# Query sum-of-squares path in the dilated attention layer: split float32r reductions replaced by column-tiled fp32 matmuls, with the constant table relaid

A Trainium2 kernel in Tile, reviewed for correctness before it was run.

## The reference

~~~python
import jax, jax.numpy as jnp
from jax import lax
import numpy as np
D_MODEL = 1024
BATCH = 1
SEQ = 512
DEPTH = 2
N_MIXERS = 2
RMS_EPS = 1e-6
L2_EPS = 1e-6
GDN_HEADS = 8
GDN_DK = 128
GDN_DV = 128
GDN_CONV = 4
GDN_CHUNK = 64
GDN_QK_WIDTH = GDN_HEADS * GDN_DK
GDN_V_WIDTH = GDN_HEADS * GDN_DV
GDN_IN_WIDTH = 2 * GDN_QK_WIDTH + 2 * GDN_V_WIDTH + 2 * GDN_HEADS
DIL_GROUPS = ((128, 1), (512, 4), (2048, 16))
N_DIL_GROUPS = 3
DIL_HEADS_PER_GROUP = 8
DIL_HEAD_DIM = 64
DIL_TOTAL_HEADS = N_DIL_GROUPS * DIL_HEADS_PER_GROUP
DIL_IN_WIDTH = 3 * DIL_TOTAL_HEADS * DIL_HEAD_DIM
DIL_OUT_WIDTH = DIL_HEADS_PER_GROUP * DIL_HEAD_DIM
ALIBI_MAX_BIAS = 8.0
FFN_HIDDEN = -(-8 * D_MODEL // (3 * 256)) * 256
kernel_name = "hybrid_gdn_dilated_swa_swiglu"
def _rmsnorm(x, w):
    xf = x.astype(jnp.float32)
    y = xf * lax.rsqrt(jnp.mean(xf * xf, axis=-1, keepdims=True) + RMS_EPS)
    return (y * w.astype(jnp.float32)).astype(x.dtype)
def _l2norm(x):
    xf = x.astype(jnp.float32)
    return xf * lax.rsqrt(jnp.sum(xf * xf, axis=-1, keepdims=True) + L2_EPS)
def _causal_depthwise_conv(x, w):
    c = x.shape[-1]
    return lax.conv_general_dilated(
        x, w[:, None, :].astype(x.dtype), window_strides=(1,),
        padding=[(w.shape[0] - 1, 0)], dimension_numbers=("NWC", "WIO", "NWC"),
        feature_group_count=c)
def _chunk_gated_delta_rule(q, k, v, g, beta):
    b, s, h, dk = q.shape
    dv = v.shape[-1]
    c = GDN_CHUNK
    nc = s // c
    def chunks(t):
        return t.reshape(b, nc, c, h, -1).transpose(0, 3, 1, 2, 4)
    q, k, v = chunks(q), chunks(k), chunks(v)
    g = g.reshape(b, nc, c, h).transpose(0, 3, 1, 2)
    beta = beta.reshape(b, nc, c, h).transpose(0, 3, 1, 2)
    gc = jnp.cumsum(g, axis=-1)
    idx = jnp.arange(c)
    causal = idx[:, None] >= idx[None, :]
    strict = idx[:, None] > idx[None, :]
    decay = jnp.exp(jnp.where(causal, gc[..., :, None] - gc[..., None, :], -jnp.inf))
    kk = jnp.einsum("bhncd,bhnmd->bhncm", k, k)
    a_mat = jnp.where(strict, kk * beta[..., :, None] * decay, 0.0) + jnp.eye(c, dtype=jnp.float32)
    rhs = jnp.concatenate([v * beta[..., None], k * (beta * jnp.exp(gc))[..., None]], axis=-1)
    sol = lax.linalg.triangular_solve(a_mat, rhs, left_side=True, lower=True, unit_diagonal=True)
    u, w = sol[..., :dv], sol[..., dv:]
    qk = jnp.einsum("bhncd,bhnmd->bhncm", q, k) * decay
    q_dec = q * jnp.exp(gc)[..., None]
    k_tail = k * jnp.exp(gc[..., -1:] - gc)[..., None]
    c_dec = jnp.exp(gc[..., -1])
    xs = (jnp.moveaxis(qk, 2, 0), jnp.moveaxis(q_dec, 2, 0), jnp.moveaxis(k_tail, 2, 0),
          jnp.moveaxis(u, 2, 0), jnp.moveaxis(w, 2, 0), jnp.moveaxis(c_dec, 2, 0))
    def step(state, inp):
        qk_c, qd_c, kt_c, u_c, w_c, cd_c = inp
        v_new = u_c - jnp.einsum("bhck,bhkv->bhcv", w_c, state)
        o_c = (jnp.einsum("bhck,bhkv->bhcv", qd_c, state)
               + jnp.einsum("bhcm,bhmv->bhcv", qk_c, v_new))
        state = state * cd_c[..., None, None] + jnp.einsum("bhck,bhcv->bhkv", kt_c, v_new)
        return state, o_c
    s0 = jnp.zeros((b, h, dk, dv), jnp.float32)
    _, o = lax.scan(step, s0, xs)
    return o.transpose(1, 0, 3, 2, 4).reshape(b, s, h, dv)
def _gated_deltanet(h, w_in, conv_w, a_log, dt_bias, norm_w, w_out):
    b, s, _ = h.shape
    proj = h @ w_in
    n_qkv = 2 * GDN_QK_WIDTH + GDN_V_WIDTH
    qkv = jax.nn.silu(_causal_depthwise_conv(proj[..., :n_qkv], conv_w))
    z = proj[..., n_qkv:n_qkv + GDN_V_WIDTH].reshape(b, s, GDN_HEADS, GDN_DV)
    a = proj[..., n_qkv + GDN_V_WIDTH:n_qkv + GDN_V_WIDTH + GDN_HEADS].astype(jnp.float32)
    bb = proj[..., n_qkv + GDN_V_WIDTH + GDN_HEADS:].astype(jnp.float32)
    q = _l2norm(qkv[..., :GDN_QK_WIDTH].reshape(b, s, GDN_HEADS, GDN_DK)) * (GDN_DK ** -0.5)
    k = _l2norm(qkv[..., GDN_QK_WIDTH:2 * GDN_QK_WIDTH].reshape(b, s, GDN_HEADS, GDN_DK))
    v = qkv[..., 2 * GDN_QK_WIDTH:].reshape(b, s, GDN_HEADS, GDN_DV).astype(jnp.float32)
    beta = jax.nn.sigmoid(bb)
    g = -jnp.exp(a_log.astype(jnp.float32)) * jax.nn.softplus(a + dt_bias.astype(jnp.float32))
    o = _chunk_gated_delta_rule(q, k, v, g, beta)
    o = o * lax.rsqrt(jnp.mean(o * o, axis=-1, keepdims=True) + RMS_EPS)
    o = o * norm_w.astype(jnp.float32) * jax.nn.silu(z.astype(jnp.float32))
    return o.astype(h.dtype).reshape(b, s, GDN_V_WIDTH) @ w_out
def _dilated_group_attention(q, k, v, slopes, dilation, span):
    b, s, h, dh = q.shape
    n_sub = -(-s // dilation)
    nb = -(-n_sub // span)
    l_pad = nb * span
    t_pad = l_pad * dilation
    def to_blocks(t):
        t = jnp.pad(t, ((0, 0), (0, t_pad - s), (0, 0), (0, 0)))
        t = t.reshape(b, l_pad, dilation, h, dh).transpose(0, 2, 1, 3, 4)
        return t.reshape(b, dilation, nb, span, h, dh)
    def with_prev(t):
        prev = jnp.pad(t, ((0, 0), (0, 0), (1, 0), (0, 0), (0, 0), (0, 0)))[:, :, :-1]
        return jnp.concatenate([prev, t], axis=3)
    def from_blocks(t):
        e = t.shape[-1]
        t = t.reshape(b, dilation, l_pad, h, e).transpose(0, 2, 1, 3, 4)
        return t.reshape(b, t_pad, h, e)[:, :s]
    qb = to_blocks(q)
    kb = with_prev(to_blocks(k))
    vb = with_prev(to_blocks(v))
    scores = jnp.einsum("brnqhd,brnkhd->brnhqk", qb, kb,
                        preferred_element_type=jnp.float32) * (dh ** -0.5)
    qi = jnp.arange(span)
    kj = jnp.arange(2 * span)
    steps = qi[:, None] + span - kj[None, :]
    key_sub = jnp.arange(nb)[:, None] * span - span + kj[None, :]
    valid = ((steps >= 0) & (steps <= span))[None] & (key_sub >= 0)[:, None, :]
    bias = -slopes.astype(jnp.float32)[:, None, None] * (steps * dilation).astype(jnp.float32)
    logits = jnp.where(valid[:, None], scores + bias, -jnp.inf)
    m = jnp.max(logits, axis=-1, keepdims=True)
    p = jnp.exp(logits - m)
    l = jnp.sum(p, axis=-1)
    o = jnp.einsum("brnhqk,brnkhd->brnqhd", p, vb.astype(jnp.float32))
    o = o / l.transpose(0, 1, 2, 4, 3)[..., None]
    m_out = from_blocks(m[..., 0].transpose(0, 1, 2, 4, 3)[..., None])[..., 0]
    l_out = from_blocks(l.transpose(0, 1, 2, 4, 3)[..., None])[..., 0]
    return from_blocks(o), m_out, l_out
def _dilated_attention(h, w_in, q_norm, k_norm, w_out):
    b, s, _ = h.shape
    qkv = (h @ w_in).reshape(b, s, 3, N_DIL_GROUPS, DIL_HEADS_PER_GROUP, DIL_HEAD_DIM)
    q = _rmsnorm(qkv[:, :, 0], q_norm)
    k = _rmsnorm(qkv[:, :, 1], k_norm)
    v = qkv[:, :, 2]
    slopes = (2.0 ** (-ALIBI_MAX_BIAS * jnp.arange(1, DIL_TOTAL_HEADS + 1, dtype=jnp.float32)
                      / DIL_TOTAL_HEADS)).reshape(N_DIL_GROUPS, DIL_HEADS_PER_GROUP)
    outs, maxes, dens = [], [], []
    for gi, (window, dilation) in enumerate(DIL_GROUPS):
        o_g, m_g, l_g = _dilated_group_attention(q[:, :, gi], k[:, :, gi], v[:, :, gi],
                                                 slopes[gi], dilation, window // dilation)
        outs.append(o_g)
        maxes.append(m_g)
        dens.append(l_g)
    o_all = jnp.stack(outs)
    m_all = jnp.stack(maxes)
    l_all = jnp.stack(dens)
    wts = l_all * jnp.exp(m_all - jnp.max(m_all, axis=0, keepdims=True))
    o = jnp.sum(wts[..., None] * o_all, axis=0) / jnp.sum(wts, axis=0)[..., None]
    return o.astype(h.dtype).reshape(b, s, DIL_OUT_WIDTH) @ w_out
def _swiglu(h, w_in, w_out):
    gu = h @ w_in
    return (jax.nn.silu(gu[..., :FFN_HIDDEN]) * gu[..., FFN_HIDDEN:]) @ w_out
def setup_inputs(seed: int = 0) -> dict:
    key = jax.random.key(seed)
    ks = jax.random.split(key, 16)
    f32 = jnp.float32
    n_a = (DEPTH + 1) // 2
    n_b = DEPTH // 2
    out_scale = (2.0 * DEPTH) ** -0.5
    def nrm(k, shape, scale):
        return jax.random.normal(k, shape, f32) * scale
    def gain(k, shape):
        return 1.0 + 0.02 * jax.random.normal(k, shape, f32)
    dt = jnp.exp(jax.random.uniform(ks[6], (n_a, GDN_HEADS), f32, np.log(1e-3), np.log(1e-1)))
    return {
        "x": nrm(ks[0], (BATCH, SEQ, D_MODEL), 1.0),
        "norm_mix": gain(ks[1], (DEPTH, D_MODEL)),
        "norm_ffn": gain(ks[2], (DEPTH, D_MODEL)),
        "gdn_w_in": nrm(ks[3], (n_a, D_MODEL, GDN_IN_WIDTH), D_MODEL ** -0.5),
        "gdn_conv_w": nrm(ks[4], (n_a, GDN_CONV, 2 * GDN_QK_WIDTH + GDN_V_WIDTH), GDN_CONV ** -0.5),
        "gdn_a_log": jnp.log(jax.random.uniform(ks[5], (n_a, GDN_HEADS), f32, 1.0, 16.0)),
        "gdn_dt_bias": dt + jnp.log(-jnp.expm1(-dt)),
        "gdn_norm_w": gain(ks[7], (n_a, GDN_DV)),
        "gdn_w_out": nrm(ks[8], (n_a, GDN_V_WIDTH, D_MODEL), GDN_V_WIDTH ** -0.5 * out_scale),
        "dil_w_in": nrm(ks[9], (n_b, D_MODEL, DIL_IN_WIDTH), D_MODEL ** -0.5),
        "dil_q_norm": gain(ks[10], (n_b, DIL_HEAD_DIM)),
        "dil_k_norm": gain(ks[11], (n_b, DIL_HEAD_DIM)),
        "dil_w_out": nrm(ks[12], (n_b, DIL_OUT_WIDTH, D_MODEL), DIL_OUT_WIDTH ** -0.5 * out_scale),
        "ffn_w_in": nrm(ks[13], (DEPTH, D_MODEL, 2 * FFN_HIDDEN), D_MODEL ** -0.5),
        "ffn_w_out": nrm(ks[14], (DEPTH, FFN_HIDDEN, D_MODEL), FFN_HIDDEN ** -0.5 * out_scale),
    }
def reference(x, norm_mix, norm_ffn, gdn_w_in, gdn_conv_w, gdn_a_log, gdn_dt_bias, gdn_norm_w,
              gdn_w_out, dil_w_in, dil_q_norm, dil_k_norm, dil_w_out, ffn_w_in, ffn_w_out):
    for i in range(DEPTH):
        j = i // N_MIXERS
        hn = _rmsnorm(x, norm_mix[i])
        if i % N_MIXERS == 0:
            x = x + _gated_deltanet(hn, gdn_w_in[j], gdn_conv_w[j], gdn_a_log[j], gdn_dt_bias[j],
                                    gdn_norm_w[j], gdn_w_out[j])
        else:
            x = x + _dilated_attention(hn, dil_w_in[j], dil_q_norm[j], dil_k_norm[j], dil_w_out[j])
        x = x + _swiglu(_rmsnorm(x, norm_ffn[i]), ffn_w_in[i], ffn_w_out[i])
    return x
_drawn_inputs = setup_inputs
def setup_inputs(seed=0):
    import zlib
    import numpy as np
    out = dict(_drawn_inputs(seed))
    spreads = {}
    factors = {'norm_mix': 4.937,
     'norm_ffn': 4.918,
     'gdn_norm_w': 8.0,
     'dil_q_norm': 8.0,
     'dil_k_norm': 8.0}
    for name, (base, spread) in spreads.items():
        noise = np.random.default_rng([zlib.crc32(name.encode()), seed]).standard_normal(out[name].shape)
        drawn = base * np.exp(spread * noise) if base else spread * noise
        out[name] = __import__('jax').numpy.asarray(drawn.astype(out[name].dtype))
    for name, factor in factors.items():
        out[name] = (out[name] * factor).astype(out[name].dtype)
    return out
~~~

## The kernel before

This version passed the check below.

Parts that the change does not touch are left out, as marked.

~~~python
import heapq
import itertools
import math
from contextlib import ExitStack
import numpy as np
import concourse.bass as bass
import concourse.tile as tile
from concourse import mybir
F32 = mybir.dt.float32
F32R = mybir.dt.float32r
I32 = mybir.dt.int32
AF = mybir.ActivationFunctionType
OP = mybir.AluOpType
PSUM = bass.MemoryType.PSUM
DRAM = bass.MemoryType.DRAM
T = 512
D = 1024
KD = D // 128
NCH = T // 128
H = 8
FFN = 2816
KF = FFN // 128
FOUT = (0, 8), (8, 15), (15, 22)
EPS = 1e-6
MAGIC = float(0x5F3759DF)
PAGES = 59
APAGES = 30
SCORES = 16
VALUES = 3
LAST = ((0, 1, 2), (3,), (4,), (5,), (6,), (7,))
FBANKS = {'mm': 6, 'sm': 2, 'ch': 0}
LBANKS = {'mm': 3, 'sm': 2, 'ch': 3}
DJOBS = 'k12 q21 q00 k20 k22 k13 k11 q10 q02 q20 k21 u0 u1 q11 k02 v0 k00 q01 q22 v1 k10 k01 q12 q13 q23 k03 q03 k23 u2 u3 v2 v3'
DLANES = ('n', 'f')
JOBS = 'k2 k1 k0 k7 k3 k4 k5 q4 k6 z1 v5 v6 v1 v0 z6 q5 v2 q0 q3 q1 z0 v4 q6 q2 v3 q7 v7 z3 z2 z4 z5 z7'
SETS = ((0,), (1,), (2,), (3,), (4,), (5,), (6,), (7,))
LANES = ((0, 4), (1, 5), (2, 6), (3, 7))
LATENCY = 0.0
ALATENCY = 0.1
PRODUCT = 0.196
KEEP = 0.6
STAGGER = 8.0
SOLVED = 18.0
WARM = 9
RAW = 4.0
PACE = 0.6
LATE = 0.0
ORDER = '012W34567CWW'
SQUARES = (1, 2, 3)
ADDS = (0, 6, 7)
RAW_KEYS = (0, 1, 2)
ARRIVAL = 3.8
TILE = 0.72
ROOM = 100.0
TAPS = 2
POOL = range(1, 13)
BANKS = {'mm': 2, 'sm': 3, 'ch': 3}
ABANKS = {'mm': 3, 'sm': 3, 'ch': 2}
# ... lines 59 to 88 left out
class Weave:
    def __init__(self):
        self.now, self.n, self.heap, self.when, self.waiting, self.latency = 0.0, 0, [], {}, {}, LATENCY
    def push(self, t, gen):
        heapq.heappush(self.heap, (t, self.n, gen))
# ... lines 94 to 138 left out
class Trunk:
    def __init__(self, ctx, tc, a, out):
        self.ctx, self.tc, self.nc, self.a, self.out = ctx, tc, tc.nc, a, out
        pool = lambda name, **kw: ctx.enter_context(tc.tile_pool(name=name, **kw))
# ... lines 143 to 149 left out
        W = self.weave = Weave()
# ... lines 151 to 156 left out
    def page(self, dtype=F32):
        return self.pages.tile([128, T], dtype, name="page", bufs=PAGES)
    def bank(self):
        return self.ps.tile([128, T], F32, name="bank", bufs=8)
# ... lines 161 to 171 left out
    def rsqrt(self, y, x, pool):
        V = self.V
        t = pool.tile(list(x.shape), F32, name="rsqrt", bufs=6)
# ... lines 175 to 191 left out
    def fresh(self, n, f, w):
        W, V, S, G = self.weave, self.V, self.S, self.G
# ... lines 194 to 215 left out
    def rms_steps(self, n):
# ... lines 217 to 221 left out
        x, r = (self.small.tile([128, NCH], F32, name=i) for i in ("nx", "nr"))
# ... lines 223 to 246 left out
    def start(self):
        nc, a = self.nc, self.a
        V, S, G, P = nc.vector, nc.scalar, nc.gpsimd, nc.tensor
# ... lines 250 to 252 left out
        self.cp = self.const.tile([128, n], F32, name="cp")
# ... lines 254 to 256 left out
        self.cc = self.const.tile([128, 396], F32, name="cc")
# ... lines 258 to 274 left out
        self.ones = self.const.tile([128, 128], F32, name="ones")
        V.memset(self.ones, 1.0)
        one = self.small.tile([128, 1], F32, name="one")
# ... lines 278 to 305 left out
        def squares(k):
# ... lines 307 to 314 left out
            E = self.G if k in ADDS else self.V
# ... lines 316 to 351 left out
    def load_x(self, k, name="x"):
        t = self.page()
        self.nc.sync.dma_start(t, self.a[name][:, k * T:(k + 1) * T])
        self.x.append(t)
    def mat(self, out, lhsT, rhs, start=True, stop=True):
        self.nc.tensor.matmul(out, lhsT=lhsT, rhs=rhs, start=start, stop=stop)
        n, m = math.prod(rhs.shape[1:]), lhsT.shape[-1]
        self.weave.now += max(2 * n, n + m) * 0.833e-3
    def turn(self, out, in_, ident=None):
        self.nc.tensor.transpose(out, in_, self.ident if ident is None else ident)
        self.weave.now += 0.107
# ... lines 363 to 378 left out
    def stream(self, blocks):
        nc, W = self.nc, self.weave
        raws, halves = {}, {}
        def load(i):
            if i < len(blocks):
                src, n = blocks[i]
                raws[i] = self.wp.tile([128, n * 128], F32, name="wraw", bufs=3)
                nc.sync.dma_start(raws[i], src)
        def split(i):
# ... lines 388 to 391 left out
            h = self.wp.tile([128, n * 128], F32R, name="wh")
            l = self.wp.tile([128, n * 128], F32R, name="wl")
            halves[i] = h, l
            for c in (slice(0, n * 64), slice(n * 64, n * 128)):
                self.S.activation(h[:, c], raw[:, c], AF.Copy)
                yield self.S
                E = self.G if i in POOL else self.V
# ... lines 399 to 415 left out
    def gdn(self):
# ... lines 417 to 419 left out
        N = NCH * H
        with tc.tile_pool(name="gk", bufs=1) as gk, tc.tile_pool(name="gw", bufs=2) as gw:
# ... lines 422 to 427 left out
            kt_ = lambda n, name: gk.tile([128, n], F32, name=name)
# ... lines 429 to 523 left out
            def conv_job(ft, dst, acc, then):
# ... lines 525 to 530 left out
                yield from self.gemm_steps(ps, w, tiles, events)
                def post():
                    nonlocal ps
                    yield "rb", 0
# ... lines 535 to 568 left out
            def sumsq(ps, dst, event=None):
                for c in range(NCH):
                    junk = gw.tile([128, 128], F32, name="junk", bufs=1)
# ... lines 572 to 576 left out
            MX = [gk.tile([128, 4, NCH, 128], F32, name=f"MX{i}") for i in range(2)]
            XT = [gk.tile([128, 4, NCH, 128], F32, name=f"XT{i}") for i in range(2)]
# ... lines 579 to 626 left out
            def solve():
# ... lines 628 to 632 left out
                scr = [self.dram.tile([4, H * NCH, 32, 32], F32, name=f"scr{i}") for i in range(3)]
# ... lines 634 to 636 left out
                mk = gk.tile([128, 32, 32], F32, name="mblk")
                xb = gk.tile([128, 32, 32], F32, name="xblk")
                tb = gk.tile([128, 256], F32, name="tblk")
# ... lines 640 to 664 left out
            def merge(g):
# ... lines 666 to 673 left out
                for x in many:
                    for o in (0, 64):
                        mat(p[lo(o), x], m[lo(o + 32), x, lo(o)], xt[lo(o + 32), x, lo(o + 32)])
                S.activation(bt[lo(0)], p[lo(0)], AF.Copy)
                V.tensor_copy(bt[lo(64)], p[lo(64)])
                yield S
                yield V
                for x in many:
                    mat(p[lo(32), x], bt[lo(0), x], m[lo(0), x, lo(0)])
                    for o in (64, 0):
                        mat(p[lo(o), x], m[lo(o), x, lo(o)], bt[lo(o), x])
                S.activation(xt[lo(64), :, lo(96)], p[lo(64)], AF.Copy)
                V.tensor_copy(m[lo(32), :, lo(0)], p[lo(32)])
                S.activation(xt[lo(0), :, lo(32)], p[lo(0)], AF.Copy)
                sm.release(S)
                W.fire(("merging", g), 0.0)
# ... lines 690 to 693 left out
            def merge_half(g, half, m, xt, b):
# ... lines 695 to 698 left out
                for x in range(8):
                    mat(p[:64, x], m[64:, x, :64], xt[64:, x, 64:])
                S.activation(b, p[:64], AF.Copy)
                yield S
                for x in range(8):
                    mat(p[:64, x], m[:64, x, :64], b[:, x])
                S.activation(xt[:64, :, 64:], p[:64], AF.Copy)
                sm.release(S)
                W.fire(("merged", g, half), S)
            def group(h0):
                yield ("decay",)
                for h in range(h0, h0 + 4):
                    yield "k", h
                sk = sums[h0][2]
                f4 = lambda t: t.rearrange("p h c -> p (h c)")
                V.tensor_scalar(sk, sk, 4 * EPS, None, op0=OP.add)
                rk = gw.tile([128, 4 * NCH], F32, name="rk", bufs=4)
# ... lines 716 to 720 left out
                t = [gk.tile([128, 4, NCH], F32, name=n, bufs=2) for n in ("bv", "nb", "nbk")]
# ... lines 722 to 739 left out
            def values(h):
# ... lines 741 to 744 left out
                for c in range(NCH):
                    S.activation(vbs[h][:, ch(c)], pv[:, ch(c)], AF.Copy, scale=bv[h][:, c:c + 1])
                sm.release(S)
                W.fire(("v", h), S)
# ... lines 749 to 755 left out
            def head(h):
# ... lines 757 to 765 left out
                for c in range(NCH):
                    mat(pqk[:, ch(c)], kT[h][:, ch(c)], qT[:, ch(c)])
                V.tensor_mul(e2[h], e2[h], pqk)
                sm.release(V)
# ... lines 770 to 772 left out
                for c in range(NCH):
# ... lines 774 to 778 left out
                    else:
                        mat(pc[:, :128], kT[h][:, ch(c)], state)
                        r = gw.tile([128, 128], F32, name="r", bufs=4)
                        V.scalar_tensor_tensor(r, pc[:, :128], nbk[h][:, c:c + 1], vb[:, ch(c)],
                                               op0=OP.mult, op1=OP.add)
                        yield V
                    mat(pc[:, 128:256], xt[:, c], r)
                    vn = gw.tile([128, 128], F32, name="vn", bufs=4)
                    if c < NCH - 1:
                        vt = gw.tile([128, 128], F32, name="vt", bufs=4)
                        S.activation(vt, pc[:, 128:256], AF.Copy, scale=tail[:, i:i + 1])
                    S.activation(vn, pc[:, 128:256], AF.Copy)
                    yield S
                    if c < NCH - 1:
                        mat(pc[:, 256:384], kt[h][:, ch(c)], vt)
                    mat(pc[:, 384:], e2[h][:, ch(c)], vn)
                    if state is not None:
                        mat(pc[:, :128], qT[:, ch(c)], state)
                    if c < NCH - 1:
                        new = gw.tile([128, 128], F32, name="state", bufs=4)
# ... lines 799 to 806 left out
                    else:
                        tmp = gw.tile([128, 128], F32, name="otmp", bufs=4)
                        S.activation(tmp, pc[:, :128], AF.Copy, scale=egc[:, i:i + 1])
                        W.spawn(total(ot[:, ch(c)], tmp, pc[:, 384:], ("total", h, c)))
                    if state is None:
                        chain.release(V)
                    if c < NCH - 1:
                        state = new
                        yield max(ready - W.now, 0.0) + W.latency
                yield "total", h, NCH - 1
                for _ in range(3):
# ... lines 818 to 829 left out
            def o_scale(hs):
                for h in hs:
                    yield "o", h
                so, sq = (sums[hs[0] // 4 * 4][i][:, hs[0] % 4:hs[-1] % 4 + 1].rearrange("p h c -> p (h c)")
                          for i in (0, 1))
                c0 = EPS * 128
                V.tensor_scalar(sq, sq, c0, c0 * 4 * EPS, op0=OP.mult, op1=OP.add)
                yield V
                V.scalar_tensor_tensor(so, so, 1.0 / 128, sq, op0=OP.mult, op1=OP.add)
                ro = gw.tile([128, 4 * NCH], F32, name="ro", bufs=4)[:, :len(hs) * NCH]
                yield V
                yield from self.rsqrt(ro, so, gw)
                yield V
                for n, h in enumerate(hs):
                    for c in range(NCH):
                        i = n * NCH + c
                        S.activation(kt[h][:, ch(c)], kt[h][:, ch(c)], AF.Copy, scale=ro[:, i:i + 1])
                    yield S
                    yield sm
                    po = self.bank()
                    for c in range(NCH):
                        turn(po[:, ch(c)], kt[h][:, ch(c)])
                    S.activation(e2[h], po, AF.Copy, scale=hnw)
                    sm.release(S)
                    pages.release(S)
                    W.fire(("t", h), S)
            def gate_job(h):
                yield pages
                yield pages
                yield main
                w = next(self.ws)
                ps = self.bank()
                yield from self.gemm_steps(ps, w, tiles, events)
                def post():
                    z, th = self.page(), self.page()
                    V.tensor_mul(z, ps, self.rb)
                    main.release(V)
                    yield V
                    S.activation(th, z, AF.Tanh, scale=0.5)
# ... lines 869 to 877 left out
                    oh, ol = self.page(F32R), self.page(F32R)
                    S.activation(oh, z, AF.Copy)
                    yield S
                    V.tensor_sub(ol, z, oh.bitcast(F32))
# ... lines 882 to 884 left out
                    W.fire(("os", h), V)
                W.spawn(post())
            def key_job(h):
                for _ in range(3):
# ... lines 889 to 901 left out
            def project_job(fs):
                ps = []
                for f in fs:
                    yield main
                    ps.append(self.bank())
                ws_ = [next(self.ws) for _ in fs]
# ... lines 908 to 913 left out
                for f, p in zip(fs, ps):
                    V.tensor_add(seg(self.x[f]), seg(self.x[f]), p.rearrange("p (n r) -> p r n", r=4))
                    main.release(V)
                    W.spawn(self.fresh(1, f, self.nffn[:, :KD]))
            sums, os_, span, spent, solved = {}, {}, [], [], []
            for h in (0, 4):
                sums[h] = [gw.tile([128, 4, NCH], F32, name=n) for n in ("so", "sqq", "sk")]
# ... lines 921 to 927 left out
                W.spawn(o_scale(hs))
            for hs in LANES:
                W.spawn(lane(hs))
            make = {"k": key_job, "v": value_job, "q": query_job, "z": gate_job}
            for j in JOBS.split():
                W.run(make[j[0]](int(j[1])))
            for _ in range(2 * KD):
                pages.release(0.0)
            W.run(pages for _ in range(KD))
            self.x = []
            for k in range(KD):
                self.load_x(k, "xr")
            for fs in ((0, 1), (2,), (3,), (4,), (5,), (6,), (7,)):
                W.run(project_job(fs))
    def dconst(self):
        nc, V = self.nc, self.V
        late = self.ctx.enter_context(self.tc.tile_pool(name="late", bufs=1))
        tile = lambda n, name, dtype=F32: late.tile([128, n], dtype, name=name)
        dc = tile(512 + 96 + 146 + 2 + 36, "dc")
        nc.sync.dma_start(dc, self.a["dconsts"])
        dist = [dc[:, 0:256], dc[:, 256:384], dc[:, 384:512]]
        slopes = lambda p: dc[:, 512 + p * 24:512 + (p + 1) * 24].rearrange("p (g c h) -> p g c h", g=3, c=NCH)
        bones, wqk, eps = tile(146, "bones", F32R), tile(1, "wqk"), tile(1, "eps")
        V.tensor_copy(bones, dc[:, 608:754])
        V.scalar_tensor_tensor(wqk, dc[:, 754:755], -0.0625, dc[:, 755:756], op0=OP.mult, op1=OP.mult)
        V.memset(eps, EPS)
        self.dc = dist, slopes, bones, wqk, eps, dc[:, 756:788], dc[:, 788:792]
    def dilated(self):
        nc, tc, a = self.nc, self.tc, self.a
        mat, turn = self.mat, self.turn
        W, V, S, G, sm, chain, main = self.weave, self.V, self.S, self.G, self.sm, self.ch, self.main
        AX = mybir.AxisListType.X
        HB = NCH * 2
        ch = lambda c: slice(c * 128, (c + 1) * 128)
        seg = lambda t: t.rearrange("p (r n) -> p r n", r=4)
        mixed = lambda t, g: t if g else t.rearrange("p (r b n) -> p b r n", b=4, r=4)
        plain = lambda t, g: t if g else t.rearrange("p (b r n) -> p b r n", b=4, r=4)
        with tc.tile_pool(name="ak", bufs=1) as ak, tc.tile_pool(name="aw", bufs=2) as aw:
            dist, slopes, bones, wqk, eps, place, block = self.dc
            half = lambda h: slice(h * 64, (h + 1) * 64)
            fac = lambda i: rr[:, i].rearrange("p (g c) -> p g c", g=3)[:, :, :, None].to_broadcast([128, 3, NCH, 2])
            rr = ak.tile([128, 3, 12], F32, name="rr")
            def orders():
                yield "rb", 2
                V.tensor_copy(rr[:, 0, NCH:].rearrange("p (g c) -> p g c", g=2),
                              self.r[:, None, :].to_broadcast([128, 2, NCH]))
                t = aw.tile([128, 128], F32, name="placed", bufs=3)
                V.tensor_mul(t.rearrange("p (b n) -> p b n", b=4), place[:, None, :].to_broadcast([128, 4, 32]),
                             self.r[:, :, None].to_broadcast([128, 4, 32]))
                yield V
                yield sm
                pr = self.bank()
                mat(pr[:, :NCH], t, block)
                V.tensor_copy(rr[:, 0, :NCH], pr[:, :NCH])
                sm.release(V)
                yield V
                V.scalar_tensor_tensor(rr[:, 1], rr[:, 0], 1.0 / 64, rr[:, 0], op0=OP.mult, op1=OP.mult)
                V.reciprocal(rr[:, 2], rr[:, 0])
                W.fire(("orders",), V)
            pages, scores, spaces, both = Banks(W, APAGES), Banks(W, SCORES), Banks(W, VALUES), Banks(W, 1)
            qT, kT, vs, qs, rq, sd, om, pt, os_, done, gm = ({} for _ in range(11))
            w2, free = {}, [ak.tile([128, 2 * NCH * 192], F32, name=f"v{i}") for i in range(VALUES)]
            parts = lambda v: v.rearrange("p (t c u n) -> p t c u n", t=2, c=NCH, u=3)
            for v in free:
                for t in range(2):
                    G.memset(parts(v)[:, t, :, 1], 1.0)
            def finished(key, n):
                done[key] = done.get(key, 0) + 1
                return done[key] == n
            def squares(x, out=lambda t: t):
                sq, sh, sl = self.page(), self.page(F32R), self.page(F32R)
                S.activation(out(sq), x, AF.Square)
                yield S
                S.activation(sh, sq, AF.Copy)
                yield S
                G.tensor_sub(sl, sq, sh.bitcast(F32))
                yield G
                return sq, sh, sl
            def q_post(g, p, ps):
                q = self.page()
                S.activation(plain(q, g), mixed(ps, g), AF.Copy, scale=wqk)
                sq, sh, sl = yield from squares(mixed(ps, g), lambda t: plain(t, g))
                main.release(0.0)
                pages.release(0.0)
                qT[g, p] = q
                qs[g, p] = sh, sl
                W.fire(("q", g, p), G)
            def k_post(g, p, ps):
                t = self.page()
                yield "rb", 2
                V.tensor_mul(plain(t, g), mixed(ps, g), mixed(self.rb, g))
                main.release(V)
                yield V
                sq, sh, sl = yield from squares(t)
                y = self.page()
                yield sm
                pn = self.bank()
                self.nc.tensor.matmul(pn, lhsT=bones[:, :128], rhs=sh, start=True, stop=False)
                self.nc.tensor.matmul(pn, lhsT=bones[:, :128], rhs=sl, start=False, stop=True)
                W.now += 0.427
                pages.release(0.0)
                pages.release(0.0)
                S.activation(y, pn, AF.Ln, bias=eps)
                S.activation(y, y, AF.Exp, scale=-0.5)
                S.activation(sq, y, AF.Square)
                yield S
                V.scalar_tensor_tensor(sq, pn, EPS, sq, op0=OP.add, op1=OP.mult)
                sm.release(V)
                yield V
                V.scalar_tensor_tensor(y, sq, -3.0, y, op0=OP.add, op1=OP.mult)
                yield V
                pages.release(0.0)
                V.tensor_mul(t, t, y)
                pages.release(V)
                kT[g, p] = t
                W.fire(("k", g, p), V)
            def v_job(i):
# ... lines 1045 to 1047 left out
                for c, b in (0, 0), (0, 1), (1, 0), (1, 1), (2, 0), (3, 0), (2, 1), (3, 1):
                    wh, wl, n = blocks[b]
                    if b == 0:
                        yield main
                        ps[c] = self.bank()[:, :256]
                    for k in range(4):
                        if c == 0:
                            yield "x", 2, b * 4 + k
                        xh, xl = self.xs[2, b * 4 + k]
                        for t, (x, w) in enumerate(((xh, wh), (xl, wh), (xh, wl))):
                            self.nc.tensor.matmul(ps[c], lhsT=x[:, ch(c)], rhs=w[:, k * 256:(k + 1) * 256],
                                                  start=b + k + t == 0, stop=b == 1 and k == 3 and t == 2)
                            W.now += 0.12
                        if c == 3 and k == 3:
                            W.fire(("used", n))
# ... lines 1063 to 1066 left out
            def v_post(i, c, ps, v):
                yield "rb", 2
                S.activation(parts(v)[:, :, c, ::2], ps.rearrange("p (t h n) -> p t h n", t=2, h=2), AF.Copy,
                             scale=self.r[:, c:c + 1])
                main.release(S)
                if c == NCH - 1:
                    for t in range(2):
# ... lines 1074 to 1082 left out
            def u_post(i, ps):
                v, t = vs[0, i]
                yield "rb", 2
                y = self.page()
                V.tensor_mul(plain(y, 0), mixed(ps, 0), mixed(self.rb, 0))
                main.release(V)
                yield V
                yield sm
                pt = self.bank()
                for c in range(NCH):
                    turn(pt[:, ch(c)], y[:, ch(c)])
                S.activation(parts(v)[:, t, :, ::2], pt.rearrange("p (c h n) -> p c h n", c=NCH, h=2), AF.Copy)
                sm.release(S)
                pages.release(S)
                W.fire(("v", 0, i), S)
            def job(names):
                posts = []
                for j in names:
                    post, n = {"q": (q_post, 4), "k": (k_post, 5)}[j[0]]
                    for _ in range(n):
                        yield pages
                    posts.append(lambda ps, f=post, g=int(j[1]), p=int(j[2]): f(g, p, ps))
                yield from self.together(posts, 2)
            def factors(p):
                yield ("orders",)
                for g in range(3):
                    yield "q", g, p
                yield sm
                t = self.bank()
                for g in range(3):
                    for i, s in enumerate(qs[g, p]):
                        self.nc.tensor.matmul(t[:6], lhsT=bones[:, 128 + g * 6:134 + g * 6], rhs=s,
                                              start=g + i == 0, stop=g + i == 3)
                        W.now += 0.2134
                        pages.release(0.0)
                yield pages
                sums = self.page()[:6]
                S.activation(sums, t[:6], AF.Copy)
                yield S
                for c in range(NCH):
                    turn(t[:, c * 6:c * 6 + 6], sums[:, ch(c)], self.ident[:6, :6])
                pages.release(0.0)
                x = aw.tile([128, 3, NCH, 2], F32, name="fx", bufs=3)
                y = aw.tile([128, 3, NCH, 2], F32, name="fy", bufs=3)
                f = lambda t: t.rearrange("p g c h -> p (g c h)")
                V.tensor_mul(x, t[:, :24].rearrange("p (c g h) -> p g c h", c=NCH, g=3), fac(1))
                sm.release(V)
                yield V
                V.tensor_scalar(f(x), f(x), EPS, None, op0=OP.add)
                yield V
                yield from self.rsqrt(f(y), f(x), aw)
                yield V
                V.tensor_mul(x, x, y)
                rq[p] = aw.tile([128, 3, NCH, 2], F32, name="rq", bufs=4)
                V.tensor_mul(rq[p], y, fac(0))
                yield V
                V.tensor_mul(x, x, fac(2))
                yield V
                sd[p] = aw.tile([128, 3, NCH, 2], F32, name="sd", bufs=4)
                V.tensor_mul(sd[p], x, slopes(p))
                W.fire(("rq", p), V)
            def to_keys(t, n, key):
                yield chain
                ps = self.bank()
                for c in range(n):
                    turn(ps[:, ch(c)], t[:, ch(c)])
                if key[1] == 2:
                    S.activation(t[:, :n * 128], ps[:, :n * 128], AF.Copy)
                    chain.release(S)
                    yield S
# ... lines 1153 to 1157 left out
            def exchange(p, h, i, own):
                t = aw.tile([128, 128], F32, name="placed", bufs=3)
                V.tensor_mul(t.rearrange("p (b n) -> p b n", b=4), place[:, None, :].to_broadcast([128, 4, 32]),
                             own[:, :, None].to_broadcast([128, 4, 32]))
                gm[p, h, i] = t
# ... lines 1163 to 1165 left out
                ps = self.bank()
                mat(ps[:, :NCH], gm[p, h, 1 - i], block)
                om[p, h, i] = aw.tile([128, NCH], F32, name=f"om{i}", bufs=8)
                V.tensor_tensor(om[p, h, i], own, ps[:, :NCH], op=OP.min)
                sm.release(V)
                yield V
            def near(p):
# ... lines 1173 to 1175 left out
                mx = [aw.tile([128, NCH], F32, name="mx0", bufs=8) for _ in range(2)]
                for bs in ((0, 1), (2, 3)):
# ... lines 1178 to 1185 left out
                    for b in bs:
                        k0 = max(b - 1, 0)
                        n = (b + 1 - k0) * 128
                        for h in range(2):
                            mat(ps[h][:, o:o + n], qT[0, p][half(h), ch(b)], kT[0, p][half(h), k0 * 128:(b + 1) * 128])
                        spans.append((b, o, n))
                        o += n
                    W.now -= 0.9 * 0.5 * o * 2 * 0.833e-3 * 2
                    both.release(0.0)
                    for h in range(2):
                        t = aw.tile([128, T], F32, name="pp", bufs=SCORES)
                        for b, o, n in spans:
                            V.scalar_tensor_tensor(t[:, o:o + n], dist[0][:, 256 - n:], sd[p][:, 0, b, h:h + 1],
                                                   ps[h][:, o:o + n], op0=OP.mult, op1=OP.add)
                            yield V.next()
                            V.reduce_max(mx[h][:, b:b + 1], t[:, o:o + n], axis=AX)
                            yield V.next()
                        sm.release(V)
# ... lines 1204 to 1210 left out
            def near_rest(p, h, mx, ts):
                yield from exchange(p, h, 0, mx)
                for i, (t, spans) in enumerate(ts):
                    for b, o, n in spans:
                        S.activation(t[:, o:o + n], t[:, o:o + n], AF.Exp, bias=om[p, h, 0][:, b:b + 1],
# ... lines 1216 to 1220 left out
            def far(p):
                yield "rq", p
                mx = [aw.tile([128, 2, NCH], F32, name="mx12", bufs=8) for _ in range(2)]
                ts = [], []
                for g in (1, 2):
# ... lines 1226 to 1232 left out
                    for c in range(NCH):
                        for h in range(2):
                            mat(ps[h][:, ch(c)], qT[g, p][half(h), ch(c)], kT[g, p][half(h), ch(c)])
                    W.now -= 0.9 * 0.853
                    both.release(0.0)
                    for h in range(2):
                        t = aw.tile([128, T], F32, name="pp", bufs=SCORES)
                        for c in range(NCH):
                            V.scalar_tensor_tensor(t[:, ch(c)], dist[g], sd[p][:, g, c, h:h + 1], ps[h][:, ch(c)],
                                                   op0=OP.mult, op1=OP.add)
                            yield V.next()
                        sm.release(V)
                        V.reduce_max(mx[h][:, g - 1], seg(t), axis=AX)
                        yield V.next()
                        ts[h].append(t)
# ... lines 1248 to 1265 left out
            def value(p, h):
# ... lines 1267 to 1275 left out
                for c in range(NCH):
                    for g in (1, 2):
                        mat(po[:, ch(c)], value(g, c), pt[p, g, h, 1][:, ch(c)], c == 0 and g == 1, False)
                    yield 0.1
                pieces = [pt[p, i, h, 0][:, ch(c)] for i in range(2) for c in range(3 + i)]
                for t, (b, kb) in zip(pieces, ((0, 0), (1, 0), (1, 1), (2, 1), (2, 2), (3, 2), (3, 3))):
                    mat(seg(po)[:, :, b * 32:(b + 1) * 32], value(0, kb), t, False, b == kb == 3)
                    if b == kb:
                        yield 0.1
# ... lines 1285 to 1308 left out
                if finished((p, "out"), 2):
                    oh, ol = self.page(F32R), self.page(F32R)
                    S.activation(oh, o, AF.Copy)
                    yield S
                    V.tensor_sub(ol, o, oh.bitcast(F32))
# ... lines 1314 to 1321 left out
            def project_job(fs):
                ps = []
                for f in fs:
                    yield main
                    ps.append(self.bank())
                for f in fs:
# ... lines 1328 to 1334 left out
                for f, p in zip(fs, ps):
                    V.tensor_add(self.x[f], self.x[f], p)
                    main.release(V)
                    W.spawn(self.fresh(3, f, self.nffn[:, KD:]))
            def lane(steps):
# ... lines 1340 to 1355 left out
            self.divide(LBANKS)
            for i, fs in enumerate(LAST):
                W.run(project_job(fs))
                if i == 0:
                    self.divide(FBANKS)
            W.latency = LATENCY
    def ffn(self, layer):
        nc, W, V, S, G, main = self.nc, self.weave, self.V, self.S, self.G, self.main
        n = 2 * layer + 1
        self.divide(FBANKS)
        with self.tc.tile_pool(name=f"f{layer}", bufs=1) as fp:
            gs, hs = {}, {}
            def gate(j, ps):
                yield "rb", n
                g = self.page()
                V.tensor_mul(g, ps, self.rb)
                main.release(V)
                yield V
                S.activation(g, g, AF.Silu)
                gs[j] = g
                W.fire(("g", n, j), S)
            def up(j, ps):
                yield "rb", n
                u = self.page()
                V.tensor_mul(u, ps, self.rb)
                main.release(V)
                yield V
                yield "g", n, j
# ... lines 1384 to 1386 left out
                hl = fp.tile([128, T], F32R, name="hl", bufs=KF)
                S.activation(hh, u, AF.Copy)
                yield S
                V.tensor_sub(hl, u, hh.bitcast(F32))
                hs[j] = hh, hl
                W.fire(("h", n, j), V)
            def project_job(f):
                yield main
                ps = self.bank()
                events = [("h", n, k) for k in range(KF)]
# ... lines 1397 to 1399 left out
                V.tensor_add(self.x[f], self.x[f], ps)
                main.release(V)
                W.spawn(self.store(f) if layer else self.fresh(2, f, self.nmix[:, KD:]))
            for j in range(KF):
# ... lines 1404 to 1446 left out
def layout(i):
# ... lines 1448 to 1456 left out
    rep = lambda v: np.broadcast_to(v, (128, H))
    a["params"] = np.concatenate([features(i["norm_mix"]), features(i["norm_ffn"]), convw, rep(i["gdn_a_log"][0]),
                                  rep(i["gdn_dt_bias"][0]), features(i["gdn_norm_w"])], axis=1)
    a["w0o"] = blocks(i["gdn_w_out"][0])
    wi = i["ffn_w_in"]
# ... lines 1462 to 1473 left out
    a["dwo"] = np.ascontiguousarray(w.reshape(4, 2, 128, T).transpose(0, 2, 1, 3)).reshape(4, 128, 2 * T)
    p = np.arange(128)
    ident = np.eye(128)
    upper = p[:, None] <= p[None, :]
    late = np.where(p[:, None] > p[None, :], 1e30, 0.0)
    heads = p[:, None] % H == np.arange(H)[None, :]
    chunks = p[:, None] // H % NCH == np.arange(NCH)[None, :]
    a["consts"] = np.concatenate([ident, upper, late, heads, chunks], axis=1).astype(np.float32)
    far = 1e20
    q = p % 32 * 4 + p // 32
    d = q[:, None] - q[None, :]
    d0 = np.concatenate([np.where(d <= 0, d + 128, far), np.where(d >= 0, d, far)], axis=1)
    d = p[:, None] - p[None, :]
    d1 = np.where(d >= 0, 4 * d, far)
    d2 = np.where((d >= 0) & (d % 4 == 0), 4 * d, far)
    head = lambda pair: np.arange(3)[:, None, None] * 8 + 2 * pair + np.arange(2)[None, None, :]
    slopes = [np.broadcast_to(-(2.0 ** (-8.0 * (head(pair) + 1) / 24)), (3, NCH, 2)).reshape(-1) for pair in range(4)]
    slopes = np.broadcast_to(np.concatenate(slopes), (128, 96))
    same = (p[:, None] // 64 == p[None, :] // 64) / 64.0
    which = [np.where(np.arange(6) // 2 == g, p[:, None] // 64 == np.arange(6) % 2, 0) for g in range(3)]
    table = np.concatenate([d0, d1, d2, slopes, same] + which, axis=1).astype(np.float32)
    place = p[:, None] % 32 == np.arange(32)[None, :]
    block = p[:, None] // 32 == np.arange(4)[None, :]
    places = np.concatenate([place, block], axis=1).astype(np.float32)
    norms = [np.tile(i[n][0], 2)[:, None] for n in ("dil_q_norm", "dil_k_norm")]
    a["dconsts"] = np.concatenate([table] + norms + [places], axis=1)
    return a
def kernel(**inputs):
    import concourse.bacc as bacc
    from concourse.bass_utils import run_bass_kernel_spmd
    arrays = layout(inputs)
    nc = bacc.Bacc("TRN2", target_bir_lowering=False, num_devices=1)
    a = {k: nc.dram_tensor("in_" + k, v.shape, F32, kind="ExternalInput").ap() for k, v in arrays.items()}
    out = nc.dram_tensor("out_y", (128, KD * T), F32, kind="ExternalOutput").ap()
    with tile.TileContext(nc) as tc, ExitStack() as ctx:
        build(ctx, tc, a, out)
    r = run_bass_kernel_spmd(nc, [{"in_" + k: v for k, v in arrays.items()}], core_ids=[0])
    y = r.results[0]["out_y"].reshape(128, KD, 4, 128).transpose(3, 2, 1, 0).reshape(1, T, D)
    return np.ascontiguousarray(y)
~~~

## The change

The change cuts the work needed for the query norms. Each query job now squares its projection straight out of PSUM into one fp32 page, instead of building a rounded page and a residual page. For a head pair, three fp32 matmuls against a 32-column selector put the per-head sums of the three groups into three 32-partition strips of one bank, where they can overlap on the array. One 96-row copy and four transposes then bring the sums back to token order, and the constant table carries the selector in place of the old 18 columns.

~~~diff
--- before.py
+++ after.py
@@ -942,17 +942,17 @@
     def dconst(self):
         nc, V = self.nc, self.V
         late = self.ctx.enter_context(self.tc.tile_pool(name="late", bufs=1))
         tile = lambda n, name, dtype=F32: late.tile([128, n], dtype, name=name)
-        dc = tile(512 + 96 + 146 + 2 + 36, "dc")
+        dc = tile(512 + 96 + 160 + 2 + 36, "dc")
         nc.sync.dma_start(dc, self.a["dconsts"])
         dist = [dc[:, 0:256], dc[:, 256:384], dc[:, 384:512]]
         slopes = lambda p: dc[:, 512 + p * 24:512 + (p + 1) * 24].rearrange("p (g c h) -> p g c h", g=3, c=NCH)
-        bones, wqk, eps = tile(146, "bones", F32R), tile(1, "wqk"), tile(1, "eps")
-        V.tensor_copy(bones, dc[:, 608:754])
-        V.scalar_tensor_tensor(wqk, dc[:, 754:755], -0.0625, dc[:, 755:756], op0=OP.mult, op1=OP.mult)
+        bones, wqk, eps = tile(128, "bones", F32R), tile(1, "wqk"), tile(1, "eps")
+        V.tensor_copy(bones, dc[:, 608:736])
+        V.scalar_tensor_tensor(wqk, dc[:, 768:769], -0.0625, dc[:, 769:770], op0=OP.mult, op1=OP.mult)
         V.memset(eps, EPS)
-        self.dc = dist, slopes, bones, wqk, eps, dc[:, 756:788], dc[:, 788:792]
+        self.dc = dist, slopes, bones, dc[:, 736:768], wqk, eps, dc[:, 770:802], dc[:, 802:806]
     def dilated(self):
         nc, tc, a = self.nc, self.tc, self.a
         mat, turn = self.mat, self.turn
         W, V, S, G, sm, chain, main = self.weave, self.V, self.S, self.G, self.sm, self.ch, self.main
@@ -962,9 +962,9 @@
         seg = lambda t: t.rearrange("p (r n) -> p r n", r=4)
         mixed = lambda t, g: t if g else t.rearrange("p (r b n) -> p b r n", b=4, r=4)
         plain = lambda t, g: t if g else t.rearrange("p (b r n) -> p b r n", b=4, r=4)
         with tc.tile_pool(name="ak", bufs=1) as ak, tc.tile_pool(name="aw", bufs=2) as aw:
-            dist, slopes, bones, wqk, eps, place, block = self.dc
+            dist, slopes, bones, which, wqk, eps, place, block = self.dc
             half = lambda h: slice(h * 64, (h + 1) * 64)
             fac = lambda i: rr[:, i].rearrange("p (g c) -> p g c", g=3)[:, :, :, None].to_broadcast([128, 3, NCH, 2])
             rr = ak.tile([128, 3, 12], F32, name="rr")
             def orders():
@@ -993,11 +993,11 @@
                     G.memset(parts(v)[:, t, :, 1], 1.0)
             def finished(key, n):
                 done[key] = done.get(key, 0) + 1
                 return done[key] == n
-            def squares(x, out=lambda t: t):
+            def squares(x):
                 sq, sh, sl = self.page(), self.page(F32R), self.page(F32R)
-                S.activation(out(sq), x, AF.Square)
+                S.activation(sq, x, AF.Square)
                 yield S
                 S.activation(sh, sq, AF.Copy)
                 yield S
                 G.tensor_sub(sl, sq, sh.bitcast(F32))
@@ -1005,14 +1005,14 @@
                 return sq, sh, sl
             def q_post(g, p, ps):
                 q = self.page()
                 S.activation(plain(q, g), mixed(ps, g), AF.Copy, scale=wqk)
-                sq, sh, sl = yield from squares(mixed(ps, g), lambda t: plain(t, g))
-                main.release(0.0)
-                pages.release(0.0)
+                qs[g, p] = self.page()
+                S.activation(plain(qs[g, p], g), mixed(ps, g), AF.Square)
+                main.release(S)
                 qT[g, p] = q
-                qs[g, p] = sh, sl
-                W.fire(("q", g, p), G)
+                W.fire(("q", g, p), S)
+                yield S
             def k_post(g, p, ps):
                 t = self.page()
                 yield "rb", 2
                 V.tensor_mul(plain(t, g), mixed(ps, g), mixed(self.rb, g))
@@ -1021,10 +1021,10 @@
                 sq, sh, sl = yield from squares(t)
                 y = self.page()
                 yield sm
                 pn = self.bank()
-                self.nc.tensor.matmul(pn, lhsT=bones[:, :128], rhs=sh, start=True, stop=False)
-                self.nc.tensor.matmul(pn, lhsT=bones[:, :128], rhs=sl, start=False, stop=True)
+                self.nc.tensor.matmul(pn, lhsT=bones, rhs=sh, start=True, stop=False)
+                self.nc.tensor.matmul(pn, lhsT=bones, rhs=sl, start=False, stop=True)
                 W.now += 0.427
                 pages.release(0.0)
                 pages.release(0.0)
                 S.activation(y, pn, AF.Ln, bias=eps)
@@ -1097,9 +1097,9 @@
                 W.fire(("v", 0, i), S)
             def job(names):
                 posts = []
                 for j in names:
-                    post, n = {"q": (q_post, 4), "k": (k_post, 5)}[j[0]]
+                    post, n = {"q": (q_post, 2), "k": (k_post, 5)}[j[0]]
                     for _ in range(n):
                         yield pages
                     posts.append(lambda ps, f=post, g=int(j[1]), p=int(j[2]): f(g, p, ps))
                 yield from self.together(posts, 2)
@@ -1109,24 +1109,22 @@
                     yield "q", g, p
                 yield sm
                 t = self.bank()
                 for g in range(3):
-                    for i, s in enumerate(qs[g, p]):
-                        self.nc.tensor.matmul(t[:6], lhsT=bones[:, 128 + g * 6:134 + g * 6], rhs=s,
-                                              start=g + i == 0, stop=g + i == 3)
-                        W.now += 0.2134
-                        pages.release(0.0)
+                    mat(t[g * 32:g * 32 + 32], which, qs[g, p])
+                    pages.release(0.0)
+                W.now -= 2 * 0.853
                 yield pages
-                sums = self.page()[:6]
-                S.activation(sums, t[:6], AF.Copy)
+                sums = self.page()[:96]
+                S.activation(sums, t[:96], AF.Copy)
                 yield S
                 for c in range(NCH):
-                    turn(t[:, c * 6:c * 6 + 6], sums[:, ch(c)], self.ident[:6, :6])
+                    turn(t[:, c * 96:c * 96 + 96], sums[:, ch(c)], self.ident[:96, :96])
                 pages.release(0.0)
                 x = aw.tile([128, 3, NCH, 2], F32, name="fx", bufs=3)
                 y = aw.tile([128, 3, NCH, 2], F32, name="fy", bufs=3)
                 f = lambda t: t.rearrange("p g c h -> p (g c h)")
-                V.tensor_mul(x, t[:, :24].rearrange("p (c g h) -> p g c h", c=NCH, g=3), fac(1))
+                V.tensor_mul(x, t[:, :384].rearrange("p (c g h) -> p g c h", c=NCH, g=3)[:, :, :, :2], fac(1))
                 sm.release(V)
                 yield V
                 V.tensor_scalar(f(x), f(x), EPS, None, op0=OP.add)
                 yield V
@@ -1489,10 +1487,10 @@
     head = lambda pair: np.arange(3)[:, None, None] * 8 + 2 * pair + np.arange(2)[None, None, :]
     slopes = [np.broadcast_to(-(2.0 ** (-8.0 * (head(pair) + 1) / 24)), (3, NCH, 2)).reshape(-1) for pair in range(4)]
     slopes = np.broadcast_to(np.concatenate(slopes), (128, 96))
     same = (p[:, None] // 64 == p[None, :] // 64) / 64.0
-    which = [np.where(np.arange(6) // 2 == g, p[:, None] // 64 == np.arange(6) % 2, 0) for g in range(3)]
-    table = np.concatenate([d0, d1, d2, slopes, same] + which, axis=1).astype(np.float32)
+    which = p[:, None] // 64 == np.arange(32)
+    table = np.concatenate([d0, d1, d2, slopes, same, which], axis=1).astype(np.float32)
     place = p[:, None] % 32 == np.arange(32)[None, :]
     block = p[:, None] // 32 == np.arange(4)[None, :]
     places = np.concatenate([place, block], axis=1).astype(np.float32)
     norms = [np.tile(i[n][0], 2)[:, None] for n in ("dil_q_norm", "dil_k_norm")]
~~~

## The check

The check is the build for the chip, then a run in the instruction-level simulator with its race detector on. The run must end, and the outputs must be finite and agree with the reference within bounds. The ways it can end:

A. it passes
B. a data race: two accesses to the same memory (SBUF, PSUM or DRAM) that nothing orders, a PSUM bank conflict among them
C. a semaphore race: a wait that different increments can meet, or an increment or clear that is not ordered with a wait and can change what the wait sees
D. deadlock or hang: instructions wait on each other for ever, whether the build finds the cycle, the simulator stops, or the run times out
E. NaN or inf turns up in an output or on the way
F. wrong values: finite, but they differ from the reference by more than the check allows
G. a read of memory that was never written or still holds another tile's data, or an access out of bounds
H. the build refuses the kernel: no space, an operand or instruction that the hardware rules do not allow, or a check of the builder such as low-precision accumulation
I. the chip stops the program with an error

## The review, before the run

**Constant table.** `layout` concatenates d0, d1, d2 (512 columns), slopes (96), same (128) and which (32). That ends at 768. The two norms follow at 768 and 769, and places takes 36 more, for 806 in all. The tile is `512 + 96 + 160 + 2 + 36` = 806. The slices `608:736`, `736:768`, `768:769`, `769:770`, `770:802` and `802:806` all match. `which = p[:, None] // 64 == np.arange(32)` is a [128, 32] boolean, promoted by the concatenation. Column 0 selects the first head, column 1 the second, and the other 30 are zero. `self.dc` is packed and unpacked in the same order of eight. SBUF does not grow: `dc` gains 56 bytes per partition and `bones` loses 72.

**Matmuls into strips.** `mat(t[g * 32:g * 32 + 32], which, qs[g, p])` has K=128, M=32, N=512, with both operands plain F32. The output starts at partition 0, 32 or 64, and 512 fp32 fill exactly one bank. By the Trainium skill's PSUM page, a starting matmul clears written-bits only over the quadrants it writes, so the three groups do not disturb each other. No accumulation spans calls. Fp32 outputs at partitions 32 and 64 already occur in `merge`, as in `mat(p[lo(32), x], ...)`. The skill's TensorE page places a column tile by the output's start partition. Float32r is no longer used here, so its forced full column group does not matter.

**Uninitialised reads.** All 96 rows of `t` are written, because the zero selector columns write zeros. `S.activation(sums, t[:96], AF.Copy)` therefore reads only defined data. Rows 96 to 127 of the `sums` page are never read, since the transposes use `sums[:, ch(c)]` with `self.ident[:96, :96]`.

**Transposes and readback.** Outputs cover columns `c * 96:c * 96 + 96`, ending at 384, inside the bank. They overwrite bytes that the copy reads, and Tile orders that write after the read as it did with six columns. The sum for group g, head h, chunk c sits at column `c*96 + g*32 + h`. The view `"p (c g h) -> p g c h"` infers h=32, and `[:, :, :, :2]` gives [128, 3, 4, 2], the shape of `x` and `fac(1)`. VectorE has one PSUM input, with three free dimensions.

**Page accounting.** A query job used to take four pages, release one in the post and two in `factors`, and keep `q`. It now takes two and releases one in `factors`, again keeping `q`. Each release follows the emission of the matmul that reads the page. Even if every lane lagged, persistent use through `DJOBS` stays small. After `q20` it is five keys plus five queries at two pages, which is 15 of 30. `factors(0)` returns three. `factors` therefore can still get its one page for `sums`.

**Main bank.** Both ACT reads of `ps` are emitted before `main.release(S)`. Firing `("q", g, p)` on S is right, as S writes both pages. The final `yield S` keeps `q_post` a generator.

**Callers.** `squares(x)` lost its `out` argument. The visible remaining caller, `k_post`, passes a plain page. `bones` is now 128 wide and used whole.

**Numerics.** Squares are taken from the same PSUM values before the row factor, with the same `plain`/`mixed` permutation for group 0. An fp32 product with ones and zeros is at least as accurate as the old two-term split. EPS and `rr` use are unchanged.

**Least trusted place.** The estimated clock changes: `W.now -= 2 * 0.853` after three charges of 0.853 leaves one. Jobs also finish earlier, so the whole layer is emitted in another order. Small tags such as `placed` (bufs=3) could then see more live tiles. An exchange's `placed` tile is read by the partner exchange's matmul, and the one in `orders` by its own matmul; each needs that tile, `block` and a bank, and has no later `placed` tile as an operand. No cycle appears in the visible code. The omitted lane code leaves a small residue for D. A builder rule on the 128x32 fp32 tile leaves a little for H.

Chances: A 90%, B 1%, C 0.5%, D 3%, E 0.5%, F 2%, G 1%, H 1.5%, I 0.5%.

Forecast: A

## The result

The version passed the check. It also gave the right result on a Trainium2 chip.

## Which parts matter

Each of these was run through the same check:

- the change without its part at lines 946 to 946 (from `dc = tile(512 + 96 + 146 + 2 + 36, "dc")`) of the kernel before: was refused by the build ("AssertionError: in_.size() = 103168, out.size() = 101376 in_.shape = (128, 806), out.shape = (128, 792) /   line 1507, in kernel: build(ctx, tc, a, out) /   line 1428, in build: t.dconst()")
- the change without its part at lines 1025 to 1026 (from `self.nc.tensor.matmul(pn, lhsT=bones[:, :128], rhs=sh, start=True, sto`) of the kernel before: passed the check
- the change without its part at lines 1101 to 1123 (from `post, n = {"q": (q_post, 4), "k": (k_post, 5)}[j[0]]`) of the kernel before: was refused by the build ("IndexError: slice (Some(128), Some(134), None) for dimension 1 is out of range [0, 128] for [128, 128] /   line 1355, in dilated: W.run(job(names) if names[0][0] in "qk" else {"u": u_job, "v": v_job}[names[0][0]](int(names[0][1]))) /   line 134, in run: self.step()")

## Why

The change passes because three layouts were moved together and the page counts match the new jobs.

**Constant table.** `layout` now builds 512 + 96 + 128 + 32 + 2 + 36 = 806 columns. The tile `dc = tile(512 + 96 + 160 + 2 + 36, "dc")` is also 806 wide. With the old size the build stopped: `out.shape = (128, 792)` against `in_.shape = (128, 806)`. The message compares total sizes and says nothing of the offsets inside the table. The inner offsets `736:768`, `768:769`, `769:770`, `770:802` and `802:806` are kept right by the order of the concatenation. A slip there, such as leaving `dc[:, 754:755]` for the query norm, would read zeros out of `which` and give wrong values with no complaint about size (not run).

**`bones` and its readers.** The tile shrinks from 146 to 128 columns. With the old `factors` and `job` kept, the build refused the slice 128 to 134 on `[128, 128]`. So the old selector cannot silently read something else. With the old `bones[:, :128]` kept in `k_post`, the check passed: on a 128-wide tile it is the same operand.

**Three strips in one bank.** `mat(t[g * 32:g * 32 + 32], which, qs[g, p])` writes partitions 0–31, 32–63 and 64–95. Each call starts and stops its own group in its own quadrant, so no partial sum depends on another call's bits. The selector has 32 columns, of which 30 are zero, so all 96 rows that `S.activation(sums, t[:96], AF.Copy)` reads have been written. A two-column selector would have left 30 unwritten rows per strip inside that read (not run).

**Reuse of the bank by the transposes.** They write columns 0–383 of the same `t`. Each takes `sums` as input, and `sums` is written by the copy that reads `t`. The data dependence therefore already places the overwrite after the read.

**Read-back.** The sum for chunk c, group g, head h lands at column `c * 96 + g * 32 + h`. The view `"p (c g h) -> p g c h"` over 384 columns gives h a size of 32, and `[:, :, :, :2]` keeps the two real heads. The result has the shape of `x` and `fac(1)`.

**Pages.** A query job used to claim four pages, free one in `q_post` and two in `factors`, and leave `q`. It now claims two, frees one in `factors`, and again leaves `q`. Had the claim stayed at 4, two counted pages per query would never have come back. Over the 12 queries in `DJOBS` that is 24 of the 30 in `APAGES` (not run).

**Main bank.** Both ScalarE reads of `ps`, the copy with `wqk` and the square, come before `main.release(S)`. The event `("q", g, p)` is fired on `S`, the engine that writes both pages.

**Numerics.** The squares are taken from the same unscaled `ps`, and the selector holds ones and zeros as before. The factor `1.0 / 64` is still applied in `rr[:, 1]`.

**What the evidence does not settle.** No run isolates the page counts, the 32-column width or the inner offsets; these rest on reading the code. `W.now -= 2 * 0.853` and the shorter query job can alter the order of emission. The pass shows that this order works, not that others would. Nothing shown measures a gain in speed.

## On a chip

This version also gave the right result on a Trainium2 chip, so nothing about its values in that run is left open. The three column tiles write one PSUM bank and may do so at the same time; the PSUM page of the Trainium skill says different column tiles may, on disjoint partitions. Whether the three matmuls overlap as `W.now` assumes is shown by nothing here.

## The review in hindsight

The forecast was right. Two steps decided it: "All 96 rows of `t` are written, because the zero selector columns write zeros", which closed the uninitialised read, and the count of pages claimed and released per query job. The table arithmetic, 806 against 806, was confirmed by the build error when the old width was kept.

One step was looser than its wording. "Even if every lane lagged, persistent use through `DJOBS` stays small" was counted only as far as `q20`, where it gives 15 of 30. If `factors` never ran, 12 keys and 12 queries would hold 12 + 24 = 36, more than `APAGES`. The firmer argument was the comparison with the old kernel: pages held by a query until `factors` fall from three to two, and the version with three passed.

For the transposes, the review leaned on Tile's ordering. The code already shows it through data: each transpose reads `sums`, which the copy out of `t` writes.

It named the changed clock and emission order as its least trusted place and gave D only a small chance, which fits the result.

## What to carry to other kernels

When a packed constant table changes width, recompute every later offset from the order of concatenation. The build caught a wrong total size and a slice past the end here, but a wrong offset inside the table would still fit. When small matmul outputs are spread over 32-partition strips and read back as one block, check that every row of the block is written. When a job stops making some of its buffers, change its claims and its releases together and compare the held count with the version that passed.
